# A change to a kernel

A Trainium2 kernel in Tile. Each change is traced through the code before it is run; then its result is given, and at the end why.

## The inputs

From the reference program:

~~~python
D_MODEL = 1024
BATCH = 1
SEQ = 1024
DEPTH = 2
HEAD_DIM = 64
DIFF_HEADS = D_MODEL // (4 * HEAD_DIM)
FOX_HEADS = D_MODEL // (2 * HEAD_DIM)
DIFF_QK = DIFF_HEADS * 2 * HEAD_DIM
DIFF_V = DIFF_HEADS * 2 * HEAD_DIM
FOX_QK = FOX_HEADS * HEAD_DIM
FOX_V = FOX_HEADS * HEAD_DIM
ATTN_IN_SPLIT = (DIFF_QK, DIFF_QK, DIFF_V, FOX_QK, FOX_QK, FOX_V, FOX_HEADS)
ATTN_IN_WIDTH = sum(ATTN_IN_SPLIT)
ATTN_OUT_WIDTH = DIFF_V + FOX_V
Q_BLOCK = 128
FORGET_BIAS_INIT = 3.0
RNN_BLOCK_W = 128
RNN_WIDTH = (4 * D_MODEL // 3) // RNN_BLOCK_W * RNN_BLOCK_W
RNN_BLOCKS = RNN_WIDTH // RNN_BLOCK_W
CONV_WIDTH = 4
RG_C = 8.0
D_FF = 4 * D_MODEL
PLE_DIM = 256
N_ATTN_LAYERS = (DEPTH + 1) // 2
N_REC_LAYERS = DEPTH // 2
NORM_EPS = 1e-6
SUBLN_EPS = 1e-5
kernel_name = "hybrid_diff_fox_rglru_block"
~~~

The reference program's inputs, by name, type and shape:

~~~text
x: float32 [1, 1024, 1024]
p: float32 [2, 1, 1024, 256]
ln_mix_pre: float32 [2, 1024]
ln_mix_post: float32 [2, 1024]
ln_mlp_pre: float32 [2, 1024]
ln_mlp_post: float32 [2, 1024]
mlp_w_up: float32 [2, 1024, 4096]
mlp_w_down: float32 [2, 4096, 1024]
ple_w_proj: float32 [2, 256, 1024]
ple_norm: float32 [2, 1024]
ple_w_gate: float32 [2, 1024, 1024]
attn_w_in: float32 [1, 1024, 3080]
attn_b_forget: float32 [1, 8]
attn_w_out: float32 [1, 1024, 1024]
diff_lambda_q1: float32 [1, 64]
diff_lambda_k1: float32 [1, 64]
diff_lambda_q2: float32 [1, 64]
diff_lambda_k2: float32 [1, 64]
diff_subln: float32 [1, 128]
rec_w_in: float32 [1, 1024, 2560]
rec_conv_w: float32 [1, 4, 1280]
rec_conv_b: float32 [1, 1280]
rec_wx: float32 [1, 10, 128, 128]
rec_bx: float32 [1, 1280]
rec_wa: float32 [1, 10, 128, 128]
rec_ba: float32 [1, 1280]
rec_a_param: float32 [1, 1280]
rec_w_out: float32 [1, 1280, 1024]
~~~

## The kernel

This version passes the check below.

~~~python
import math
from contextlib import ExitStack
import concourse.bass as bass
import concourse.tile as tile
from concourse import bass_utils, mybir
from concourse.masks import make_identity
from concourse._compat import with_exitstack
F32 = mybir.dt.float32
F32R = mybir.dt.float32r
BF16 = mybir.dt.bfloat16
AF = mybir.ActivationFunctionType
ALU = mybir.AluOpType
PSUM = bass.MemoryType.PSUM
DRAM = bass.MemoryType.DRAM
P = 128
S = 1024
D = 1024
NT = S // P
KB = D // P
HD = 64
DH = 4
FH = 8
PD = 256
FF = 4096
RW = 1280
RB = RW // P
EPS = 1e-6
SUB_EPS = 1e-5
LAM_INIT = 0.8 - 0.6 * math.exp(-0.3 * 0)
NEG = -1.0e30
BIG = 3.0e38
WE = 1056
@with_exitstack
def tile_hybrid_trunk(
    ctx: ExitStack,
    tc: tile.TileContext,
    x, p, ln_mix_pre, ln_mix_post, ln_mlp_pre, ln_mlp_post, mlp_w_up, mlp_w_down,
    ple_w_proj, ple_norm, ple_w_gate, attn_w_in, attn_b_forget, attn_w_out,
    diff_lambda_q1, diff_lambda_k1, diff_lambda_q2, diff_lambda_k2, diff_subln,
    rec_w_in, rec_conv_w, rec_conv_b, rec_wx, rec_bx, rec_wa, rec_ba,
    rec_a_param, rec_w_out,
    out,
    stop_after=None,
):
    nc = tc.nc
    def f32(ap):
        return ap.bitcast(F32)
    const = ctx.enter_context(tc.tile_pool(name="const", bufs=1))
    dram = ctx.enter_context(tc.tile_pool(name="dram", bufs=1, space=DRAM))
    upool = ctx.enter_context(tc.tile_pool(name="upool", bufs=1))
    wpool = ctx.enter_context(tc.tile_pool(name="wpool", bufs=3))
    ps = ctx.enter_context(tc.tile_pool(name="ps", bufs=2, space=PSUM))
    ident = const.tile([P, P], F32, name="ident")
    make_identity(nc, ident)
    nhalf = const.tile([P, 1], F32, name="nhalf")
    nc.vector.memset(nhalf, -0.5)
    onesm = const.tile([P, P], F32, name="onesm")
    nc.vector.memset(onesm, 1.0 / P)
    one1 = const.tile([P, 1], F32, name="one1")
    nc.vector.memset(one1, 1.0)
    u_h = [upool.tile([P, KB, 512], F32R, name=f"uh{t}") for t in range(2)]
    u_l = [upool.tile([P, KB, 512], F32R, name=f"ul{t}") for t in range(2)]
    hD = [dram.tile([P, D], F32, name=f"hD{t}") for t in range(NT)]
    eD = [[dram.tile([P, D], F32, name=f"eD{l}_{t}") for t in range(NT)] for l in range(2)]
    def mm_bank(i=0):
        return ps.tile([P, 512], F32, name="mm" if i % 2 == 0 else "tp")
    def split(dst_h, dst_l, src):
        nc.scalar.copy(out=dst_h, in_=src)
        nc.vector.tensor_tensor(out=dst_l, in0=src, in1=f32(dst_h), op=ALU.subtract)
    class W:
        pass
    wslots = [(wpool, "wA", 3)] * 3
    wcount = [0]
    def stage(src, a, n):
        raw = wpool.tile([P, WE], F32, name="wraw", bufs=2)
        pool, tag, nb = wslots[wcount[0] % len(wslots)]
        wcount[0] += 1
        wh = pool.tile([P, WE], F32R, name=tag + "h", bufs=nb)
        wl = pool.tile([P, WE], F32R, name=tag + "l", bufs=nb)
        tot = a * n
        nc.sync.dma_start(out=raw[:, :tot].rearrange("p (a n) -> p a n", n=n), in_=src)
        split(wh[:, :tot], wl[:, :tot], raw[:, :tot])
        w = W()
        w.h = wh[:, :tot].rearrange("p (a n) -> p a n", n=n)
        w.l = wl[:, :tot].rearrange("p (a n) -> p a n", n=n)
        return w
    def stage_k(wap, k0, nk, c0, ncol):
        src = wap[k0 * P:(k0 + nk) * P, c0:c0 + ncol].rearrange("(k q) c -> q k c", q=P)
        return stage(src, nk, ncol)
    def stage_row(wap, r0):
        return stage_k(wap, r0, 1, 0, D)
    def mm3(dst, lh, ll, rh, rl, start, stop):
        nc.tensor.matmul(dst, lh, rh, start=start, stop=False)
        nc.tensor.matmul(dst, lh, rl, start=False, stop=False)
        nc.tensor.matmul(dst, ll, rh, start=False, stop=stop)
    def feat_group(dst, w, th):
        for kb in range(KB):
            mm3(dst, w.h[:, kb, :], w.l[:, kb, :], u_h[th][:, kb, :], u_l[th][:, kb, :],
                kb == 0, kb == KB - 1)
    def tok_group(dst, tb, pick, nkb=KB, lhs=None):
        th, j = divmod(tb, 4)
        sl = slice(j * P, (j + 1) * P)
        for kb in range(nkb):
            if kb < KB:
                lh, ll = u_h[th][:, kb, sl], u_l[th][:, kb, sl]
            else:
                lh, ll = lhs(kb, th, sl)
            rh, rl = pick(kb)
            mm3(dst, lh, ll, rh, rl, kb == 0, kb == nkb - 1)
    def rms(small, junk, src, n=D, eps=EPS):
        ss = small.tile([P, 1], F32, name="ss", bufs=4)
        nc.scalar.activation(out=junk, in_=src, func=AF.Square, accum_out=ss)
        ms = small.tile([P, 1], F32, name="ms", bufs=4)
        nc.gpsimd.tensor_scalar(out=ms, in0=ss, scalar1=1.0 / n, scalar2=eps,
                                op0=ALU.mult, op1=ALU.add)
        rs = small.tile([P, 1], F32, name="rs", bufs=4)
        nc.gpsimd.tensor_tensor(out=rs, in0=ms, in1=nhalf, op=ALU.pow)
        return rs
    def scale_gain(dst, src, rs, g):
        nc.vector.scalar_tensor_tensor(out=dst, in0=src, scalar=rs, in1=g,
                                       op0=ALU.mult, op1=ALU.mult)
    def to_u(tb, n):
        th, j = divmod(tb, 4)
        for hf in range(2):
            tp = ps.tile([P, 512], F32, name="tp")
            for q in range(4):
                kb = hf * 4 + q
                nc.tensor.transpose(tp[:, q * P:(q + 1) * P], n[:, kb * P:(kb + 1) * P], ident)
            dh = u_h[th][:, hf * 4:(hf + 1) * 4, j * P:(j + 1) * P]
            dl = u_l[th][:, hf * 4:(hf + 1) * 4, j * P:(j + 1) * P]
            split(dh, dl, tp.rearrange("p (k t) -> p k t", t=P))
    pend = []
    def to_u_later(tb, n):
        pend.append((tb, n))
    def need_u(tbs):
        todo = [q for q in pend if q[0] in tbs]
        pend[:] = [q for q in pend if q[0] not in tbs]
        for tb, n in todo:
            to_u(tb, n)
    def bcast_row(dst, row):
        nc.sync.dma_start(out=dst, in_=row.broadcast_to(list(dst.shape)))
    def log_sigmoid(dst, z, work, nm):
        shp = list(z.shape)
        def t(n):
            return work.tile(shp, F32, name=f"{nm}_{n}")
        az, e, d, t1, t2, acc = t("az"), t("e"), t("d"), t("t1"), t("t2"), t("acc")
        nc.vector.scalar_tensor_tensor(out=az, in0=z, scalar=-1.0, in1=z, op0=ALU.mult, op1=ALU.max)
        nc.scalar.activation(out=e, in_=az, func=AF.Exp, scale=-1.0)
        nc.vector.tensor_scalar(out=d, in0=e, scalar1=2.0, scalar2=None, op0=ALU.add)
        nc.vector.reciprocal(out=d, in_=d)
        nc.vector.tensor_tensor(out=t1, in0=e, in1=d, op=ALU.mult)
        nc.vector.tensor_tensor(out=t2, in0=t1, in1=t1, op=ALU.mult)
        nc.vector.memset(acc, 1.0 / 17.0)
        for k in range(15, 0, -2):
            nc.vector.tensor_tensor(out=acc, in0=acc, in1=t2, op=ALU.mult)
            nc.vector.tensor_scalar(out=acc, in0=acc, scalar1=1.0 / k, scalar2=None, op0=ALU.add)
        nc.vector.tensor_tensor(out=acc, in0=acc, in1=t1, op=ALU.mult)
        nc.vector.tensor_scalar(out=d, in0=z, scalar1=0.0, scalar2=None, op0=ALU.min)
        nc.vector.scalar_tensor_tensor(out=dst, in0=acc, scalar=-2.0, in1=d, op0=ALU.mult, op1=ALU.add)
    cols = const.tile([P, 81], F32, name="cols")
    lsp = const.tile([P, RB], F32, name="lsp")
    nlsp = const.tile([P, RB], F32, name="nlsp")
    bfg = const.tile([P, FH], F32, name="bfg")
    neglam = const.tile([P, 1], F32, name="neglam")
    CW, CB, BX, BA, AP_, SUB = 0, 40, 50, 60, 70, 80
    def setup_small(work):
        rows = work.tile([81, P], F32, name="rows")
        nc.sync.dma_start(out=rows[0:40, :], in_=rec_conv_w[0].rearrange("j (n q) -> (j n) q", q=P))
        for off, ap in ((CB, rec_conv_b), (BX, rec_bx), (BA, rec_ba), (AP_, rec_a_param)):
            nc.sync.dma_start(out=rows[off:off + RB, :], in_=ap[0].rearrange("(n q) -> n q", q=P))
        nc.sync.dma_start(out=rows[80:81, :], in_=diff_subln)
        tp = ps.tile([P, 512], F32, name="tp")
        nc.tensor.transpose(tp[:, 0:81], rows, ident[0:81, 0:81])
        nc.scalar.copy(out=cols, in_=tp[:, 0:81])
        log_sigmoid(lsp, cols[:, AP_:AP_ + RB], work, "la")
        nc.vector.tensor_scalar(out=lsp, in0=lsp, scalar1=8.0, scalar2=None, op0=ALU.mult)
        nc.vector.tensor_scalar(out=nlsp, in0=lsp, scalar1=-1.0, scalar2=None, op0=ALU.mult)
        nc.vector.tensor_scalar(out=cols[:, SUB:SUB + 1], in0=cols[:, SUB:SUB + 1],
                                scalar1=1.0 - LAM_INIT, scalar2=None, op0=ALU.mult)
        bcast_row(bfg, attn_b_forget)
        lv = work.tile([P, 4, HD], F32, name="lv")
        for i, ap in enumerate((diff_lambda_q1, diff_lambda_k1, diff_lambda_q2, diff_lambda_k2)):
            bcast_row(lv[:, i, :], ap)
        ls = work.tile([P, 2], F32, name="ls")
        pr = work.tile([P, HD], F32, name="pr")
        for i in range(2):
            nc.vector.tensor_tensor_reduce(out=pr, in0=lv[:, 2 * i, :], in1=lv[:, 2 * i + 1, :],
                                           scale=1.0, scalar=0.0, op0=ALU.mult, op1=ALU.add,
                                           accum_out=ls[:, i:i + 1])
        nc.scalar.activation(out=ls, in_=ls, func=AF.Exp)
        nc.vector.tensor_tensor(out=neglam, in0=ls[:, 1:2], in1=ls[:, 0:1], op=ALU.subtract)
        nc.vector.tensor_scalar(out=neglam, in0=neglam, scalar1=-LAM_INIT, scalar2=None, op0=ALU.add)
    def ple_setup(layer, work, pt_tag=("pt", 2), ph_tag="pth_", pl_tag="ptl_", hl_bufs=2, e_tag=("erow", 2)):
        wt, g_ = [], []
        def one(tb):
            if not wt:
                raw = wpool.tile([P, WE], F32, name="wraw", bufs=2)
                g_.append(raw[:, 0:D])
                bcast_row(g_[0], ple_norm[layer:layer + 1, :])
                wt.extend(stage_row(ple_w_proj[layer], r) for r in range(2))
            pt = work.tile([P, PD], F32, name=pt_tag[0], bufs=pt_tag[1])
            nc.sync.dma_start(out=pt, in_=p[layer, 0, tb * P:(tb + 1) * P, :])
            tp = ps.tile([P, 512], F32, name="tp")
            for q in range(2):
                nc.tensor.transpose(tp[:, q * P:(q + 1) * P], pt[:, q * P:(q + 1) * P], ident)
            ph = work.tile([P, PD], F32R, name=ph_tag, bufs=hl_bufs)
            pl = work.tile([P, PD], F32R, name=pl_tag, bufs=hl_bufs)
            split(ph, pl, tp[:, 0:PD])
            acc = ps.tile([P, D], F32, name="sc")
            for nh in range(2):
                cs = slice(nh * 512, (nh + 1) * 512)
                for k in range(2):
                    ks = slice(k * P, (k + 1) * P)
                    mm3(acc[:, cs], ph[:, ks], pl[:, ks], wt[k].h[:, 0, cs], wt[k].l[:, 0, cs],
                        k == 0, k == 1)
            e = work.tile([P, D], F32, name=e_tag[0], bufs=e_tag[1])
            rs = rms(work, e, acc)
            scale_gain(e, acc, rs, g_[0])
            nc.sync.dma_start(out=eD[layer][tb], in_=e)
        return one
    def mixer_attention():
        qD = [dram.tile([P, S], F32, name=f"qD{b}") for b in range(8)]
        kD = [dram.tile([P, S], F32, name=f"kD{b}") for b in range(8)]
        vD = [dram.tile([S, 256], F32, name=f"vD{b}") for b in range(4)]
        oD = [dram.tile([P, S], F32, name=f"oD{b}") for b in range(8)]
        offs = [P * (q * (q + 1)) // 2 for q in range(NT + 1)]
        frD = dram.tile([FH, offs[NT]], F32, name="frD")
        w_in = attn_w_in[0]
        with ExitStack() as cx:
            at = cx.enter_context(tc.tile_pool(name="at", bufs=1))
            zt = at.tile([P, NT, FH], F32, name="zt")
            def feat_tile(c0, dst, scale):
                ws = []
                def group(th):
                    if not ws:
                        ws.append(stage_k(w_in, 0, KB, c0, P))
                    acc = mm_bank()
                    need_u(range(th * 4, th * 4 + 4))
                    feat_group(acc, ws[0], th)
                    st = at.tile([P, 512], F32, name="st", bufs=2)
                    nc.scalar.mul(out=st, in_=acc, mul=scale)
                    nc.sync.dma_start(out=dst[:, th * 512:(th + 1) * 512], in_=st)
                return [lambda th=th: group(th) for th in range(2)]
            def tok_chunk(c0, dst, extra=0):
                n = 256 + extra
                ws = []
                def group(tb):
                    if not ws:
                        ws.extend(stage_k(w_in, 4 * i, 4, c0, n) for i in range(2))
                    acc = mm_bank()
                    need_u([tb])
                    tok_group(acc[:, 0:n], tb,
                              lambda kb: (ws[kb // 4].h[:, kb % 4, :], ws[kb // 4].l[:, kb % 4, :]))
                    st = at.tile([P, 512], F32, name="st", bufs=2)
                    nc.scalar.copy(out=st[:, 0:256], in_=acc[:, 0:256])
                    nc.sync.dma_start(out=dst[tb * P:(tb + 1) * P, :], in_=st[:, 0:256])
                    if extra:
                        nc.vector.tensor_tensor(out=zt[:, tb, :], in0=acc[:, 256:n], in1=bfg, op=ALU.add)
                return [lambda tb=tb: group(tb) for tb in range(NT)]
            def load_dup(src, m):
                d = at.tile([P, S], F32, name="dup", bufs=3)
                for hf in range(2):
                    nc.sync.dma_start(out=d[hf * HD:(hf + 1) * HD, :], in_=src[m * HD:(m + 1) * HD, :])
                return d
            def load_map(blk, m):
                kd = load_dup(kD[blk], m)
                kh = at.tile([P, S], F32R, name="kh", bufs=3)
                kl = at.tile([P, S], F32R, name="kl", bufs=3)
                nc.scalar.copy(out=kh, in_=kd)
                nc.gpsimd.tensor_tensor(out=kl, in0=kd, in1=f32(kh), op=ALU.subtract)
                qd = load_dup(qD[blk], m)
                qs = at.tile([P, S], F32R, name="qs", bufs=3)
                nc.scalar.copy(out=qs, in_=qd)
                nc.gpsimd.tensor_tensor(out=qs[HD:P, :], in0=qd[HD:P, :], in1=f32(qs[HD:P, :]),
                                        op=ALU.subtract)
                return kh, kl, qs
            def load_v(c, c0):
                vr = at.tile([P, NT, P], F32, name="dup", bufs=3)
                nc.sync.dma_start(out=vr, in_=vD[c].rearrange("(k q) e -> q k e", q=P)[:, :, c0:c0 + P])
                return vr
            def softmax(mp, qb, bias):
                kh, kl, qs = mp
                w = (qb + 1) * P
                sps = ps.tile([P, D], F32, name="sc")
                ql = qs[:, qb * P:(qb + 1) * P]
                for c0 in range(0, w, 512):
                    c1 = min(w, c0 + 512)
                    nc.tensor.matmul(sps[:, c0:c1], ql, kh[:, c0:c1], start=True, stop=False)
                    nc.tensor.matmul(sps[:, c0:c1], ql, kl[:, c0:c1], start=False, stop=True)
                sn = at.tile([P, S], F32, name="sn", bufs=5)
                nm = at.tile([P, 1], F32, name="nm", bufs=6)
                nc.vector.tensor_tensor_reduce(out=sn[:, :w], in0=sps[:, :w], in1=bias, scale=-1.0,
                                               scalar=BIG, op0=ALU.add, op1=ALU.min, accum_out=nm)
                z = at.tile([P, 1], F32, name="z", bufs=6)
                nc.scalar.activation(out=sn[:, :w], in_=sn[:, :w], func=AF.Exp, scale=-1.0,
                                     bias=nm, accum_out=z)
                r = at.tile([P, 1], F32, name="r", bufs=6)
                nc.vector.reciprocal(out=r, in_=z)
                return sn, r
            def attend(g, prob, av, terms):
                def turn(i):
                    tp = ps.tile([P, 512], F32, name="tp")
                    n = 512 if i < g else 384
                    blocks = [(2 * i, 0, 0), (2 * i, 1, 1), (2 * i + 1, 0, 2), (2 * i + 1, 1, 3)]
                    if i == g:
                        blocks = [(2 * i, 0, 0), (2 * i, 1, 1), (2 * i + 1, 1, 2)]
                    for kb, j, pos in blocks:
                        nc.tensor.transpose(tp[:, pos * P:(pos + 1) * P],
                                            prob[j][:, kb * P:(kb + 1) * P], ident)
                    th = at.tile([P, 512], F32R, name="pth", bufs=3)
                    tl = at.tile([P, 512], F32R, name="ptl", bufs=3)
                    split(th[:, :n], tl[:, :n], tp[:, :n])
                    return th, tl
                def product(i, pt):
                    for kk in range(2):
                        kb = 2 * i + kk
                        full = not (i == g and kk == 1)
                        rc = slice(kk * 256, kk * 256 + (256 if full else P))
                        oc = slice(0, 256) if full else slice(P, 256)
                        for t, (lh, which) in enumerate(terms):
                            nc.tensor.matmul(av[:, oc], lh[:, kb, :], pt[which][:, rc],
                                             start=(kb == 0 and t == 0),
                                             stop=(kb == 2 * g + 1 and t == len(terms) - 1))
                prev = turn(0)
                for i in range(1, g + 1):
                    cur = turn(i)
                    product(i - 1, prev)
                    prev = cur
                product(g, prev)
            class Diff:
                def __init__(self, h):
                    self.h = h
                def load(self):
                    h = self.h
                    self.bias = at.tile([P, S], F32, name="bias", bufs=2)
                    slope = 2.0 ** (-8.0 * (h + 1) / DH)
                    nc.gpsimd.iota(self.bias, pattern=[[1, S]], base=-(S - P), channel_multiplier=-1,
                                   allow_small_or_imprecise_dtypes=True)
                    nc.vector.tensor_scalar(out=self.bias, in0=self.bias, scalar1=slope, scalar2=None,
                                            op0=ALU.mult)
                    nc.gpsimd.affine_select(out=self.bias, in_=self.bias, pattern=[[-1, S]],
                                            compare_op=ALU.is_ge, fill=NEG, base=S - P,
                                            channel_multiplier=1)
                    self.mp = [load_map(h, m) for m in range(2)]
                    vr = load_v(h // 2, (h % 2) * P)
                    self.vh = at.tile([P, NT, P], F32R, name="vh")
                    self.vl = at.tile([P, NT, P], F32R, name="vl")
                    split(self.vh, self.vl, vr)
                def scores(self, g):
                    prob = []
                    for j in range(2):
                        qb = 2 * g + j
                        w = (qb + 1) * P
                        b = self.bias[:, S - w:S]
                        p0, r0 = softmax(self.mp[0], qb, b)
                        p1, r1 = softmax(self.mp[1], qb, b)
                        c1 = at.tile([P, 1], F32, name="c1", bufs=4)
                        nc.vector.tensor_tensor(out=c1, in0=r1, in1=neglam, op=ALU.mult)
                        nc.scalar.mul(out=p0[:, :w], in_=p0[:, :w], mul=r0)
                        nc.vector.scalar_tensor_tensor(out=p0[:, :w], in0=p1[:, :w], scalar=c1,
                                                       in1=p0[:, :w], op0=ALU.mult, op1=ALU.add)
                        prob.append(p0)
                    return prob
                def values(self, g, prob):
                    h = self.h
                    av = mm_bank()[:, 0:256]
                    attend(g, prob, av, [(self.vh, 0), (self.vh, 1), (self.vl, 0)])
                    o = at.tile([P, 256], F32, name="ot", bufs=2)
                    nc.scalar.copy(out=o, in_=av)
                    def norm():
                        tq = ps.tile([P, 512], F32, name="tp")
                        for j in range(2):
                            nc.tensor.transpose(tq[:, j * P:(j + 1) * P], o[:, j * P:(j + 1) * P], ident)
                        oq = at.tile([P, 256], F32, name="oq", bufs=2)
                        for j in range(2):
                            js = slice(j * P, (j + 1) * P)
                            rs = rms(at, oq[:, js], tq[:, js], n=P, eps=SUB_EPS)
                            nc.vector.tensor_scalar(out=oq[:, js], in0=tq[:, js], scalar1=rs, scalar2=None,
                                                    op0=ALU.mult)
                        def back():
                            tb_ = ps.tile([P, 512], F32, name="tp")
                            for j in range(2):
                                nc.tensor.transpose(tb_[:, j * P:(j + 1) * P], oq[:, j * P:(j + 1) * P], ident)
                            of = at.tile([P, 256], F32, name="of", bufs=2)
                            nc.scalar.mul(out=of, in_=tb_[:, 0:256], mul=cols[:, SUB:SUB + 1])
                            nc.sync.dma_start(out=oD[h][:, g * 256:(g + 1) * 256], in_=of)
                        later.append(back)
                    later.append(norm)
            class Fox:
                def __init__(self, h, direct):
                    self.h, self.direct = h, direct
                def load(self):
                    pr, s = divmod(self.h, 2)
                    self.pr, self.s = pr, s
                    self.mn, self.lw = ((slice(0, HD), slice(HD, P)) if s == 0 else
                                        (slice(HD, P), slice(0, HD)))
                    self.mp = load_map(4 + pr, s)
                    vr = load_v(2 + pr // 2, (pr % 2) * P)
                    self.vs = at.tile([P, NT, P], F32R, name="vh" if s == 0 else "vl")
                    split(self.vs[:, :, self.mn], self.vs[:, :, self.lw], vr[:, :, s * HD:(s + 1) * HD])
                def scores(self, g):
                    prob = []
                    for j in range(2):
                        qb = 2 * g + j
                        w = (qb + 1) * P
                        b = at.tile([P, S], F32, name="bias", bufs=2)
                        nc.sync.dma_start(out=b[:, :w],
                                          in_=frD[self.h:self.h + 1, offs[qb]:offs[qb] + w].broadcast_to([P, w]))
                        nc.gpsimd.affine_select(out=b[:, w - P:w], in_=b[:, w - P:w], pattern=[[-1, P]],
                                                compare_op=ALU.is_ge, fill=NEG, base=0,
                                                channel_multiplier=1)
                        pq, r = softmax(self.mp, qb, b[:, :w])
                        nc.vector.tensor_scalar(out=pq[:, :w], in0=pq[:, :w], scalar1=r, scalar2=None,
                                                op0=ALU.mult)
                        prob.append(pq)
                    return prob
                def values(self, g, prob):
                    mn, lw = self.mn, self.lw
                    av = mm_bank()[:, 0:256]
                    attend(g, prob, av, [(self.vs, 0), (self.vs, 1)])
                    tmp = at.tile([P, 256], F32, name="ot", bufs=2)
                    nc.scalar.copy(out=tmp[mn, :], in_=av[lw, :])
                    o = at.tile([P, 256], F32, name="of", bufs=2)
                    nc.vector.tensor_tensor(out=o[mn, :], in0=av[mn, :], in1=tmp[mn, :], op=ALU.add)
                    if self.direct:
                        th, cc = divmod(g, 2)
                        cs = slice(cc * 256, (cc + 1) * 256)
                        split(u_h[th][mn, 4 + self.pr, cs], u_l[th][mn, 4 + self.pr, cs], o[mn, :])
                    else:
                        nc.sync.dma_start(out=oD[4 + self.pr][mn, g * 256:(g + 1) * 256], in_=o[mn, :])
            def forget_bias():
                lf = at.tile([P, NT, FH], F32, name="lf")
                log_sigmoid(lf, zt, at, "lf")
                fr = at.tile([P, S], F32, name="dup", bufs=3)
                tp = ps.tile([P, D], F32, name="sc")
                for tb in range(NT):
                    nc.tensor.transpose(tp[0:FH, tb * P:(tb + 1) * P], lf[:, tb, :], ident)
                nc.scalar.copy(out=fr[0:FH, :], in_=tp[0:FH, :])
                cum = at.tile([P, S], F32, name="dup", bufs=3)
                nc.vector.tensor_tensor_scan(out=cum[0:FH, :], data0=one1[0:FH, :].to_broadcast([FH, S]),
                                             data1=fr[0:FH, :], initial=0.0, op0=ALU.mult, op1=ALU.add)
                for qb in range(NT):
                    w = (qb + 1) * P
                    rel = at.tile([P, S], F32, name="sn", bufs=5)
                    nc.vector.tensor_scalar(out=rel[0:FH, :w], in0=cum[0:FH, :w], scalar1=-1.0,
                                            scalar2=cum[0:FH, qb * P:qb * P + 1], op0=ALU.mult, op1=ALU.add)
                    nc.sync.dma_start(out=frD[:, offs[qb]:offs[qb] + w], in_=rel[0:FH, :w])
            def reload():
                for b in (0, 1, 2, 3, 6, 7, 4):
                    t = at.tile([P, S], F32, name="dup", bufs=3)
                    nc.sync.dma_start(out=t, in_=oD[b])
                    for th in range(2):
                        cs = slice(th * 512, (th + 1) * 512)
                        split(u_h[th][:, b, :], u_l[th][:, b, :], t[:, cs])
            def feats(blk):
                c = blk * P if blk < 4 else 1536 + (blk - 4) * P
                return feat_tile(c, qD[blk], HD ** -0.5), feat_tile(c + 512, kD[blk], 1.0)
            order = [0, 1, 2, 3, 6, 7, 4, 5]
            heads = {b: [Diff(b)] if b < 4 else [Fox(2 * (b - 4) + s, b == 5) for s in range(2)]
                     for b in order}
            vchunk = {0: (1024, 0, 0), 2: (1280, 1, 0), 6: (2816, 3, FH), 4: (2560, 2, 0)}
            def block_work(blk):
                q, k = feats(blk)
                w = q + k
                if blk in vchunk:
                    c0, i, ex = vchunk[blk]
                    v = tok_chunk(c0, vD[i], extra=ex)
                    w = (v + [forget_bias] + w) if ex else (w + v)
                return w
            q, k = feats(0)
            c0, i, ex = vchunk[0]
            for f in [q[0], k[0], q[1], k[1]] + tok_chunk(c0, vD[i]):
                f()
            ple = ple_setup(0, at, ("st", 2), "pth", "ptl", 3, ("dup", 3))
            work_of = {b: block_work(order[n + 1]) if n + 1 < len(order) else
                       [lambda tb=tb: ple(tb) for tb in range(NT)] for n, b in enumerate(order)}
            units = [(b, hd, g) for b in order for hd in heads[b] for g in range(4)]
            left = {b: len([1 for u in units if u[0] == b]) for b in order}
            later = []
            loaded = set()
            def ensure(hd):
                if id(hd) not in loaded:
                    loaded.add(id(hd))
                    hd.load()
            ensure(units[0][1])
            probs = {0: units[0][1].scores(0)}
            for i, (blk, hd, g) in enumerate(units):
                work = work_of[blk]
                def fill(frac):
                    k = math.ceil(len(work) / max(1, left[blk] - 1) * frac)
                    for _ in range(min(k, len(work))):
                        work.pop(0)()
                if left[blk] == 1:
                    fill(1e9)
                if i + 1 < len(units):
                    _, nhd, ng = units[i + 1]
                    ensure(nhd)
                    probs[i + 1] = nhd.scores(ng)
                fill(0.5)
                run, later[:] = later[:], []
                for f in run:
                    f()
                hd.values(g, probs.pop(i))
                fill(1.0)
                left[blk] -= 1
                if blk == 5 and left[blk] == 7:
                    reload()
    def mixer_recurrent(hyD):
        w_in = rec_w_in[0]
        HALO = 3
        with ExitStack() as cx:
            rp = cx.enter_context(tc.tile_pool(name="rp", bufs=1))
            g1 = ple_setup(1, rp)
            def col(off, n):
                return cols[:, off + n:off + n + 1]
            for c in range(RB // 2):
                blks = (2 * c, 2 * c + 1)
                ys, xcs, xhs, gxs, gas, a_s = {}, {}, {}, {}, {}, {}
                wxr = {n: stage_k(w_in, 0, KB, RW + n * P, P) for n in blks}
                xrs = {n: rp.tile([P, HALO + S], F32, name="xr", bufs=2) for n in blks}
                order = [(n, th) for th in range(2) for n in blks] if c == 0 else \
                        [(n, th) for n in blks for th in range(2)]
                for n, th in order:
                    if th == 0:
                        nc.vector.memset(xrs[n][:, 0:HALO], 0.0)
                    need_u(range(th * 4, th * 4 + 4))
                    acc = mm_bank(th)
                    feat_group(acc, wxr[n], th)
                    nc.scalar.copy(out=xrs[n][:, HALO + th * 512:HALO + (th + 1) * 512], in_=acc)
                for n in blks:
                    xr = xrs[n]
                    xc = rp.tile([P, S], F32, name="xc", bufs=2)
                    nc.scalar.activation(out=xc, in_=xr[:, HALO:HALO + S], func=AF.Identity,
                                         scale=col(CW + 3 * RB, n), bias=col(CB, n))
                    for j in range(3):
                        nc.vector.scalar_tensor_tensor(out=xc, in0=xr[:, j:j + S], scalar=col(CW + j * RB, n),
                                                       in1=xc, op0=ALU.mult, op1=ALU.add)
                    xcs[n] = xc
                    xh = rp.tile([P, S], F32R, name="xh", bufs=2)
                    xl = rp.tile([P, S], F32R, name="xl", bufs=2)
                    split(xh, xl, xc)
                    xhs[n] = (xh, xl)
                for n in blks:
                    w = stage_k(w_in, 0, KB, n * P, P)
                    y = rp.tile([P, S], F32, name="y", bufs=3)
                    for th in range(2):
                        acc = mm_bank(th)
                        feat_group(acc, w, th)
                        nc.scalar.activation(out=y[:, th * 512:(th + 1) * 512], in_=acc,
                                             func=AF.Gelu_apprx_tanh)
                    ys[n] = y
                    wg = wpool.tile([P, WE], F32, name="wraw", bufs=2)
                    nc.sync.dma_start(out=wg[:, 0:P], in_=rec_wx[0, n])
                    nc.sync.dma_start(out=wg[:, P:2 * P], in_=rec_wa[0, n])
                    wgh = rp.tile([P, 2 * P], F32R, name="wgh", bufs=2)
                    wgl = rp.tile([P, 2 * P], F32R, name="wgl", bufs=2)
                    split(wgh, wgl, wg[:, 0:2 * P])
                    gx = rp.tile([P, S], F32, name="gx", bufs=3)
                    ga = rp.tile([P, S], F32, name="ga", bufs=2)
                    xh, xl = xhs[n]
                    for i, (dst, boff) in enumerate(((gx, BX), (ga, BA))):
                        acc = ps.tile([P, D], F32, name="sc")
                        ks = slice(i * P, (i + 1) * P)
                        for th in range(2):
                            cs = slice(th * 512, (th + 1) * 512)
                            mm3(acc[:, cs], wgh[:, ks], wgl[:, ks], xh[:, cs], xl[:, cs], True, True)
                        nc.scalar.activation(out=dst, in_=acc, func=AF.Sigmoid, bias=col(boff, n))
                    gxs[n], gas[n] = gx, ga
                for n in blks:
                    a = rp.tile([P, S], F32, name="a", bufs=2)
                    nc.scalar.activation(out=a, in_=gas[n], func=AF.Exp, scale=lsp[:, n:n + 1])
                    nc.scalar.activation(out=gas[n], in_=gas[n], func=AF.Tanh, scale=nlsp[:, n:n + 1])
                    a_s[n] = a
                    m2 = rp.tile([P, S], F32, name="m2", bufs=1)
                    nc.scalar.activation(out=m2, in_=a, func=AF.Square)
                    nc.vector.scalar_tensor_tensor(out=gas[n], in0=m2, scalar=1.0, in1=gas[n],
                                                   op0=ALU.add, op1=ALU.mult)
                    nc.vector.tensor_tensor(out=gxs[n], in0=gxs[n], in1=xcs[n], op=ALU.mult)
                for n in blks:
                    nc.scalar.activation(out=gas[n], in_=gas[n], func=AF.Sqrt)
                    nc.vector.memset(gas[n][:, 0:1], 1.0)
                    nc.vector.tensor_tensor(out=gxs[n], in0=gxs[n], in1=gas[n], op=ALU.mult)
                    hs = rp.tile([P, S], F32, name="hs", bufs=2)
                    nc.vector.tensor_tensor_scan(out=hs, data0=a_s[n], data1=gxs[n], initial=0.0,
                                                 op0=ALU.mult, op1=ALU.add)
                    nc.vector.tensor_tensor(out=hs, in0=hs, in1=ys[n], op=ALU.mult)
                    nc.sync.dma_start(out=hyD[n], in_=hs)
            for tb in range(NT):
                g1(tb)
    class Main:
        def __init__(self, mp):
            self.mp = mp
            self.acc = [mp.tile([P, D], F32, name=f"acc{t}") for t in range(NT)]
            wslots.extend([(mp, "wB", 2)] * 2)
        def gain(self, row):
            g = self.mp.tile([P, D], F32, name="gain", bufs=2)
            bcast_row(g, row)
            return g
        def hrow(self, src=None):
            t = self.mp.tile([P, D], F32, name="hrow", bufs=4)
            if src is not None:
                nc.sync.dma_start(out=t, in_=src)
            return t
        def post(self, tb, g, src):
            h = self.hrow(src)
            junk = self.mp.tile([P, 512], F32, name="r", bufs=2).bitcast(BF16)
            a = self.acc[tb]
            rs = rms(self.mp, junk, a)
            scale_gain(a, a, rs, g)
            nc.vector.tensor_tensor(out=h, in0=h, in1=a, op=ALU.add)
            return h
        def pre(self, tb, g, h):
            a = self.acc[tb]
            rs = rms(self.mp, a, h)
            scale_gain(a, h, rs, g)
            to_u_later(tb, a)
        def tok_product(self, wap, nkb, evac, lhs=None):
            for nh in range(2):
                w = [stage_k(wap, 2 * i, 2, nh * 512, 512) for i in range(nkb // 2)]
                for tb in range(NT):
                    acc = mm_bank(tb)
                    if nh == 0:
                        need_u([tb])
                    tok_group(acc, tb, lambda kb: (w[kb // 2].h[:, kb % 2, :], w[kb // 2].l[:, kb % 2, :]),
                              nkb, lhs)
                    if nh == 1:
                        need_u(range(0, tb - 1))
                    evac(tb, nh, acc)
        def mlp(self, layer, done):
            NSC = FF // 512
            for c in range(NSC):
                hid, ws = {}, {}
                order = [(fb, th) for fb in range(4) for th in range(2)]
                if c == 0:
                    order = [(0, 0), (1, 0), (0, 1), (1, 1)] + order[4:]
                for fb, th in order:
                    if fb not in ws:
                        ws[fb] = stage_k(mlp_w_up[layer], 0, KB, c * 512 + fb * P, P)
                    if c == 0:
                        need_u(range(th * 4, th * 4 + 4))
                    acc = mm_bank(th)
                    feat_group(acc, ws[fb], th)
                    r = self.mp.tile([P, 512], F32, name="r", bufs=2)
                    hh = self.mp.tile([P, 512], F32R, name="hh", bufs=8)
                    hl = self.mp.tile([P, 512], F32R, name="hl", bufs=8)
                    nc.scalar.activation(out=r, in_=acc, func=AF.Relu)
                    nc.scalar.activation(out=hh, in_=r, func=AF.Square)
                    nc.vector.tensor_tensor(out=acc, in0=r, in1=r, op=ALU.mult)
                    nc.vector.tensor_tensor(out=hl, in0=acc, in1=f32(hh), op=ALU.subtract)
                    hid[fb, th] = (hh, hl)
                wd = [stage_row(mlp_w_down[layer], c * 4 + k) for k in range(4)]
                for tb in range(NT):
                    th, j = divmod(tb, 4)
                    sl = slice(j * P, (j + 1) * P)
                    acc = ps.tile([P, D], F32, name="sc")
                    for nh in range(2):
                        cs = slice(nh * 512, (nh + 1) * 512)
                        for k in range(4):
                            hh, hl = hid[k, th]
                            mm3(acc[:, cs], hh[:, sl], hl[:, sl], wd[k].h[:, 0, cs], wd[k].l[:, 0, cs],
                                k == 0, k == 3)
                    if c == 0:
                        nc.vector.tensor_copy(out=self.acc[tb], in_=acc)
                    else:
                        nc.vector.tensor_tensor(out=self.acc[tb], in0=acc, in1=self.acc[tb], op=ALU.add)
                    if c == NSC - 1:
                        need_u(range(0, tb - 1))
                        done(tb)
        def mlp_and_ple(self, layer, last):
            g1 = self.gain(ln_mlp_post[layer:layer + 1, :])
            def after_mlp(tb):
                h = self.post(tb, g1, hD[tb])
                nc.sync.dma_start(out=hD[tb], in_=h)
                to_u_later(tb, h)
            self.mlp(layer, after_mlp)
            g2 = None if last else self.gain(ln_mix_pre[layer + 1:layer + 2, :])
            def gate(tb, nh, acc):
                cs = slice(nh * 512, (nh + 1) * 512)
                a = self.acc[tb]
                e = self.mp.tile([P, 512], F32, name="hh", bufs=8)
                h = self.mp.tile([P, 512], F32, name="hl", bufs=8)
                nc.sync.dma_start(out=e, in_=eD[layer][tb][:, cs])
                nc.sync.dma_start(out=h, in_=hD[tb][:, cs])
                sg = self.mp.tile([P, 512], F32, name="r", bufs=2)
                nc.scalar.activation(out=sg, in_=acc, func=AF.Sigmoid)
                nc.vector.tensor_tensor(out=e, in0=e, in1=sg, op=ALU.mult)
                nc.vector.tensor_tensor(out=a[:, cs], in0=h, in1=e, op=ALU.add)
                if last:
                    nc.sync.dma_start(out=out[0, tb * P:(tb + 1) * P, cs], in_=a[:, cs])
                elif nh == 1:
                    nc.sync.dma_start(out=hD[tb], in_=a)
                    n = self.hrow()
                    rs = rms(self.mp, n, a)
                    scale_gain(n, a, rs, g2)
                    to_u_later(tb, n)
            self.tok_product(ple_w_gate[layer], KB, gate)
        def mix_out(self, layer, wap, nkb, src, lhs=None):
            g1 = self.gain(ln_mix_post[layer:layer + 1, :])
            g2 = self.gain(ln_mlp_pre[layer:layer + 1, :])
            def after(tb, nh, acc):
                nc.scalar.copy(out=self.acc[tb][:, nh * 512:(nh + 1) * 512], in_=acc)
                if nh == 1:
                    h = self.post(tb, g1, src(tb))
                    nc.sync.dma_start(out=hD[tb], in_=h)
                    self.pre(tb, g2, h)
            self.tok_product(wap, nkb, after, lhs=lhs)
    with tc.tile_pool(name="start", bufs=1) as sp:
        g = sp.tile([P, D], F32, name="g0")
        xts = [sp.tile([P, D], F32, name=f"xt{t}") for t in range(NT)]
        for tb in range(NT):
            nc.sync.dma_start(out=xts[tb], in_=x[0, tb * P:(tb + 1) * P, :])
            if tb == 0:
                bcast_row(g, ln_mix_pre[0:1, :])
        for tb in range(NT):
            n = sp.tile([P, D], F32, name="xn", bufs=3)
            rs = rms(sp, n, xts[tb])
            scale_gain(n, xts[tb], rs, g)
            to_u(tb, n)
        setup_small(sp)
    mixer_attention()
    with tc.tile_pool(name="main0", bufs=1) as mp:
        m = Main(mp)
        m.mix_out(0, attn_w_out[0], KB, lambda tb: x[0, tb * P:(tb + 1) * P, :])
        m.mlp_and_ple(0, False)
        del wslots[3:]
    hyD = [dram.tile([P, S], F32, name=f"hyD{n}") for n in range(RB)]
    mixer_recurrent(hyD)
    with tc.tile_pool(name="main1", bufs=1) as mp:
        m = Main(mp)
        extra = {}
        for n in range(RB):
            t = m.hrow(hyD[n])
            for th in range(2):
                cs = slice(th * 512, (th + 1) * 512)
                if n < KB:
                    split(u_h[th][:, n, :], u_l[th][:, n, :], t[:, cs])
                else:
                    hh = mp.tile([P, 512], F32R, name="hh", bufs=8)
                    hl = mp.tile([P, 512], F32R, name="hl", bufs=8)
                    split(hh, hl, t[:, cs])
                    extra[n, th] = (hh, hl)
        m.mix_out(1, rec_w_out[0], RB, lambda tb: hD[tb],
                  lhs=lambda kb, th, sl: (extra[kb, th][0][:, sl], extra[kb, th][1][:, sl]))
        m.mlp_and_ple(1, True)
_INS = ['x', 'p', 'ln_mix_pre', 'ln_mix_post', 'ln_mlp_pre', 'ln_mlp_post', 'mlp_w_up', 'mlp_w_down',
        'ple_w_proj', 'ple_norm', 'ple_w_gate', 'attn_w_in', 'attn_b_forget', 'attn_w_out',
        'diff_lambda_q1', 'diff_lambda_k1', 'diff_lambda_q2', 'diff_lambda_k2', 'diff_subln',
        'rec_w_in', 'rec_conv_w', 'rec_conv_b', 'rec_wx', 'rec_bx', 'rec_wa', 'rec_ba',
        'rec_a_param', 'rec_w_out']
_OUTS = [((1, 1024, 1024), 'float32')]
def kernel(**inputs):
    import numpy as _np
    import concourse.bacc as _bacc
    import concourse.tile as _tile
    from concourse import mybir as _mybir
    from concourse.bass_utils import run_bass_kernel_spmd as _run
    nc = _bacc.Bacc("TRN2", target_bir_lowering=False, num_devices=1)
    arrays, args = {}, []
    for name in _INS:
        a = _np.ascontiguousarray(inputs[name])
        arrays[f"in_{name}_dram"] = a
        args.append(nc.dram_tensor(f"in_{name}_dram", a.shape, _mybir.dt.from_np(a.dtype), kind="ExternalInput").ap())
    for i, (shape, dtype) in enumerate(_OUTS):
        dt = _mybir.dt.from_np(_np.dtype(dtype))
        args.append(nc.dram_tensor(f"out_{i}_dram", shape, dt, kind="ExternalOutput").ap())
    with _tile.TileContext(nc) as tc:
        tile_hybrid_trunk(tc, *args)
    r = _run(nc, [arrays], core_ids=[0])
    got = tuple(r.results[0][f"out_{i}_dram"] for i in range(len(_OUTS)))
    return got[0]
~~~

## The check

Each version is built for the chip and then run in the instruction-level simulator with its race detector on. The run must end, and the outputs must be finite and agree with the reference within bounds. A version can fail by a data race, a semaphore race, a deadlock, NaN or inf, wrong values, a read of memory that it has not written, or a refusal by the build. The simulator fills memory that was never written with NaN and refuses most reads of bytes that still belong to an earlier tile. Tile gives a tile its slot at its first write; tiles of one tag take their slots in the order in which the code first writes them, while other ready work may be reordered; a deadlock over slots is found when the kernel is built.

## Change 1, to the kernel above

~~~diff
--- before.py
+++ after.py
@@ -328,8 +328,8 @@
                     prev = cur
                 product(g, prev)
             class Diff:
-                def __init__(self, h):
-                    self.h = h
+                def __init__(self, h, direct):
+                    self.h, self.direct = h, direct
                 def load(self):
                     h = self.h
                     self.bias = at.tile([P, S], F32, name="bias", bufs=2)
@@ -381,14 +381,23 @@
                             tb_ = ps.tile([P, 512], F32, name="tp")
                             for j in range(2):
                                 nc.tensor.transpose(tb_[:, j * P:(j + 1) * P], oq[:, j * P:(j + 1) * P], ident)
-                            of = at.tile([P, 256], F32, name="of", bufs=2)
-                            nc.scalar.mul(out=of, in_=tb_[:, 0:256], mul=cols[:, SUB:SUB + 1])
-                            nc.sync.dma_start(out=oD[h][:, g * 256:(g + 1) * 256], in_=of)
+                            sub = cols[:, SUB:SUB + 1]
+                            if self.direct:
+                                th, cc = divmod(g, 2)
+                                cs = slice(cc * 256, (cc + 1) * 256)
+                                dh, dl = u_h[th][:, h, cs], u_l[th][:, h, cs]
+                                nc.scalar.mul(out=dh, in_=tb_[:, 0:256], mul=sub)
+                                nc.vector.scalar_tensor_tensor(out=dl, in0=tb_[:, 0:256], scalar=sub, in1=f32(dh),
+                                                               op0=ALU.mult, op1=ALU.subtract)
+                            else:
+                                of = at.tile([P, 256], F32, name="of", bufs=2)
+                                nc.scalar.mul(out=of, in_=tb_[:, 0:256], mul=sub)
+                                nc.sync.dma_start(out=oD[h][:, g * 256:(g + 1) * 256], in_=of)
                         later.append(back)
                     later.append(norm)
             class Fox:
-                def __init__(self, h, direct):
-                    self.h, self.direct = h, direct
+                def __init__(self, h):
+                    self.h = h
                 def load(self):
                     pr, s = divmod(self.h, 2)
                     self.pr, self.s = pr, s
@@ -422,12 +431,7 @@
                     nc.scalar.copy(out=tmp[mn, :], in_=av[lw, :])
                     o = at.tile([P, 256], F32, name="of", bufs=2)
                     nc.vector.tensor_tensor(out=o[mn, :], in0=av[mn, :], in1=tmp[mn, :], op=ALU.add)
-                    if self.direct:
-                        th, cc = divmod(g, 2)
-                        cs = slice(cc * 256, (cc + 1) * 256)
-                        split(u_h[th][mn, 4 + self.pr, cs], u_l[th][mn, 4 + self.pr, cs], o[mn, :])
-                    else:
-                        nc.sync.dma_start(out=oD[4 + self.pr][mn, g * 256:(g + 1) * 256], in_=o[mn, :])
+                    nc.sync.dma_start(out=oD[4 + self.pr][mn, g * 256:(g + 1) * 256], in_=o[mn, :])
             def forget_bias():
                 lf = at.tile([P, NT, FH], F32, name="lf")
                 log_sigmoid(lf, zt, at, "lf")
@@ -446,7 +450,7 @@
                                             scalar2=cum[0:FH, qb * P:qb * P + 1], op0=ALU.mult, op1=ALU.add)
                     nc.sync.dma_start(out=frD[:, offs[qb]:offs[qb] + w], in_=rel[0:FH, :w])
             def reload():
-                for b in (0, 1, 2, 3, 6, 7, 4):
+                for b in (4, 5, 6, 7, 0, 1, 2):
                     t = at.tile([P, S], F32, name="dup", bufs=3)
                     nc.sync.dma_start(out=t, in_=oD[b])
                     for th in range(2):
@@ -455,21 +459,21 @@
             def feats(blk):
                 c = blk * P if blk < 4 else 1536 + (blk - 4) * P
                 return feat_tile(c, qD[blk], HD ** -0.5), feat_tile(c + 512, kD[blk], 1.0)
-            order = [0, 1, 2, 3, 6, 7, 4, 5]
-            heads = {b: [Diff(b)] if b < 4 else [Fox(2 * (b - 4) + s, b == 5) for s in range(2)]
+            order = [6, 7, 4, 5, 0, 1, 2, 3]
+            heads = {b: [Diff(b, b == 3)] if b < 4 else [Fox(2 * (b - 4) + s) for s in range(2)]
                      for b in order}
-            vchunk = {0: (1024, 0, 0), 2: (1280, 1, 0), 6: (2816, 3, FH), 4: (2560, 2, 0)}
+            vchunk = {6: (2816, 3, FH), 4: (2560, 2, 0), 0: (1024, 0, 0), 2: (1280, 1, 0)}
             def block_work(blk):
                 q, k = feats(blk)
                 w = q + k
                 if blk in vchunk:
                     c0, i, ex = vchunk[blk]
-                    v = tok_chunk(c0, vD[i], extra=ex)
-                    w = (v + [forget_bias] + w) if ex else (w + v)
+                    w = w + tok_chunk(c0, vD[i], extra=ex)
                 return w
-            q, k = feats(0)
-            c0, i, ex = vchunk[0]
-            for f in [q[0], k[0], q[1], k[1]] + tok_chunk(c0, vD[i]):
+            q, k = feats(6)
+            c0, i, ex = vchunk[6]
+            v = tok_chunk(c0, vD[i], extra=ex)
+            for f in v + [forget_bias] + q + k:
                 f()
             ple = ple_setup(0, at, ("st", 2), "pth", "ptl", 3, ("dup", 3))
             work_of = {b: block_work(order[n + 1]) if n + 1 < len(order) else
@@ -503,8 +507,12 @@
                 hd.values(g, probs.pop(i))
                 fill(1.0)
                 left[blk] -= 1
-                if blk == 5 and left[blk] == 7:
+                if blk == 3 and left[blk] == 2:
                     reload()
+            for _ in range(2):
+                run, later[:] = later[:], []
+                for f in run:
+                    f()
     def mixer_recurrent(hyD):
         w_in = rec_w_in[0]
         HALO = 3
@@ -763,7 +771,7 @@
     for i, (shape, dtype) in enumerate(_OUTS):
         dt = _mybir.dt.from_np(_np.dtype(dtype))
         args.append(nc.dram_tensor(f"out_{i}_dram", shape, dt, kind="ExternalOutput").ap())
-    with _tile.TileContext(nc) as tc:
+    with _tile.TileContext(nc, schedule_with_timeline_sim=True) as tc:
         tile_hybrid_trunk(tc, *args)
     r = _run(nc, [arrays], core_ids=[0])
     got = tuple(r.results[0][f"out_{i}_dram"] for i in range(len(_OUTS)))
~~~

### Trace

1. Hunks in diff order.
- `Diff.__init__` gains `direct`; `back()` gets a direct branch writing `u_h/u_l[th][:, h, cs]` from PSUM tag `tp`, and keeps `of` otherwise.
- `Fox` loses `direct`; its `values` always stores to `oD[4 + self.pr]`.
- `reload` list becomes (4,5,6,7,0,1,2), tag `dup`.
- `order` becomes [6,7,4,5,0,1,2,3], with `Diff(b, b == 3)`.
- `block_work` loses the forget branch; the prologue is block 6: `v + [forget_bias] + q + k`.
- The reload trigger becomes `blk == 3 and left[blk] == 2`; a two-round flush of `later` follows the loop.
- `TileContext` gets `schedule_with_timeline_sim=True`.

2. Are the direct operands legal? `nc.scalar.mul(out=dh, in_=tb_[:, 0:256], mul=sub)` reads PSUM [128,256] fp32, writes F32R in SBUF, and takes a [128,1] scale, as the old `of` line did. The Vector line has `in0=tb_` in PSUM, `in1=f32(dh)` in SBUF and `scalar=sub` in SBUF. The Trainium skill allows a VectorE instruction one tensor input from PSUM, and there is one here. All operands start at partition 0. The result is tb·sub − dh, the low part in the sign that `split` uses. For g=0,1,2,3, `divmod(g, 2)` gives (0,0),(0,1),(1,0),(1,1), with `cs` of 0:256 or 256:512, so all 1024 tokens of u block 3 are covered once.

3. Does anything still need projection input u when it is overwritten? Readers are `feat_group` and `tok_group`. Block 3's features sit in `work_of[2]`, and `if left[blk] == 1: fill(1e9)` empties that list in block 2's last unit. `work_of[3]` holds only `ple`, which reads `p`, `ple_norm` and `ple_w_proj`. The first u write is `reload()` after block 3's g=1, and `back` for g=0 comes in the g=2 iteration. All u reads precede these in code, and Tile's access tracking orders the writes after them.

4. Is `oD[2]` complete at `reload`? Block 2 g=3 appends `norm` at its end. Block 3 g=0 runs that norm, which appends `back`. Block 3 g=1 runs `back`, storing columns 768:1024, before its own `values`. Then `left[3]` goes 4→3→2 and `reload` follows. A threshold of 3 would have been too early; 2 is right. `oD[4..7]` get both 64-row halves from s=0 and s=1 for all four g, far earlier. `oD[0]` and `oD[1]` are complete too.

5. The tail: entering the g=3 iteration `later` is [back1, norm2]. Running them leaves [back2], and `values` makes it [back2, norm3]. The first flush round runs back2 and norm3, leaving [back3]; the second runs back3. Block 3 is whole before `mix_out`. The reload list plus 3 covers kb 0 to 7, so no stale projection block remains.

6. Inputs in the new order. Columns: diff q at 0, k at 512, v at 1024; fox q at 1536, k at 2048, v at 2560, gates 3072:3080. The prologue's v chunk starts at 2816 with n=264, ending at 3080; 4·264 = 1056 = `WE`. It fills `vD[3]` and `zt`, then `forget_bias` writes `frD`, all before `units[0][1].scores(0)`. `bfg` comes from `setup_small`.
- Fox blocks 6,7 have pr=2,3, giving `vD[3]`; blocks 4,5 use `vD[2]`, made in `work_of[7]`.
- Diff 0,1 use `vD[0]`, made in `work_of[5]`; Diff 2,3 use `vD[1]`, made in `work_of[1]`.
Each is drained by `fill(1e9)` before the next block's `ensure`.

7. Slots at the new Fox→Diff boundary: can it lock? In the last unit of block 5, Diff(0).`load` writes `vh` and `vl` (one slot each) before that unit's `values`. The old `vh` belongs to s=0, whose values are already emitted. The old `vl` is held by s=1 until the g=3 products. Those need `prob`, emitted one unit earlier, plus `pth`, `ptl`, `tp` and `mm`. None waits on the new `vl`; only `vr`, one of three `dup` slots, sits waiting. Tile may schedule the ready products meanwhile, so there is no cycle.

8. `sn` has five slots: two Fox probabilities live, then p0, p1, with p1 released before the second pair, giving a peak of 2+1+2 = 5. This fits. `bias` has two: the last Fox score already consumed its bias, and a Diff holds one. `kh`, `kl`, `qs` have three: old scores are emitted before the new maps load.

9. PLE now runs beside Diff rather than Fox. It shares `ss`, `ms`, `rs` (four slots) with `norm`; each of these is consumed within its own call. `pth`/`ptl` have three slots, and PLE items fall between `attend` calls, never inside one. `reload` takes seven `dup` tiles through three slots, each freed by its two splits, whose u readers are earlier. PLE's `e` frees after its store. With four units the fills still empty the list before g=3. `g_` holds one `wraw` while the two row stages use the other, and no further stage occurs in block 3.

10. Prologue weights: v holds two `wA` slots, q takes the third, and k waits for v's products, which are emitted earlier. `forget_bias` uses `dup` and `sn` before any head load, so those are free. No new tag or larger tile appears, so space is unchanged.

11. `schedule_with_timeline_sim=True` is a builder option whose body is not printed. It is taken as a scheduling choice; dependency edges still come from tile accesses. The residual risk is a different instruction order meeting a tight tag such as `vl` or `sn`, and steps 7 and 8 show no cycle on those.

12. Weighing: the riskiest new access is the overwrite of u during block 3 by `reload` and the direct `back`. It is closed by `fill(1e9)` at block 2's last unit, and `left[blk] == 2` closes the `oD[2]` read. The two-round flush closes the final columns. No fault was found; the remaining doubt lies with the scheduler option. The version is expected to pass.

Verdict before the run: it passes the check (chance of passing: 83 in 100).

### Result

The version passed the check.

## Why change 1 passed

A near version deadlocked:

~~~text
DeadlockException: Deadlock detected!
Tile wAh_565 (needed by I-568, InstTensorCopy from kernel.py::68) is waiting for a slot of tag 'wAh' (without tag= or offset=, a tile's tag is its name) of pool 'wpool' (bufs=3); all of that tag's slots are held by wAh_403, wAh_409, wAh_531.
Tile wraw_1038 (needed by I-1041, InstDMACopy from kernel.py::81) is waiting for a slot of tag 'wraw' (without tag= or offset=, a tile's tag is its name) of pool 'wpool' (bufs=2); all of that tag's slots are held by wraw_564, wraw_922.
If the tiles on a line above must be live at the same time, raise bufs= for their tag or give some of them another tag.
[cut]
~~~

From that version to this one:

~~~diff
--- before.py
+++ after.py
@@ -474,5 +474,5 @@
             c0, i, ex = vchunk[6]
             v = tok_chunk(c0, vD[i], extra=ex)
-            for f in v[0:4] + [q[0], k[0]] + v[4:8] + [forget_bias, q[1], k[1]]:
+            for f in v + [forget_bias] + q + k:
                 f()
             ple = ple_setup(0, at, ("st", 2), "pth", "ptl", 3, ("dup", 3))
@@ -508,5 +508,5 @@
                 fill(1.0)
                 left[blk] -= 1
-                if blk == 3 and left[blk] == 3:
+                if blk == 3 and left[blk] == 2:
                     reload()
             for _ in range(2):
~~~

The easiest place to break was the prologue's use of `wA`, which has three slots. `tok_chunk` stages two weights, kept until `v[7]`; `q[0]` stages the third; `k[0]` asks for a fourth.

Here the order is `for f in v + [forget_bias] + q + k:`. All eight v groups stand before `k[0]`, so nothing ahead of k's stage depends on k, and v's slots come free.

The near version ran `v[0:4] + [q[0], k[0]] + v[4:8] + [forget_bias, q[1], k[1]]`. Its message shows `wAh_565` waiting while `wAh_403`, `wAh_409` and `wAh_531` hold every slot: likely k's weight behind v's two and q's. The v pair is released only after `v[4:8]`, and q's after `q[1]`. Each of those groups takes its accumulator from `mm_bank()`, tag `mm`, after `k[0]` in code. By Tile's first-write order within a tag they cannot pass `k[0]`'s accumulator, which waits for `wAh_565`. The `wraw_1038` line likely follows: `wraw_564`, likely k's raw tile, cannot be released.

The rule comes from the check's statement on first writes; the message confirms full slots. The near version's earlier reload, `left[blk] == 3`, is not needed for this deadlock.

On a chip. No chip run of this version is shown, and a pass in the simulator leaves that open.

The trace in hindsight. Step 10 decided it: v holds two `wA` slots, q the third, and k waits for products emitted earlier; the near version breaks exactly that. The step did not name the `mm` order that closes the cycle. Step 4's count holds: at three left, block 2's last `back` has not been issued, so `oD[2]` columns 768:1024 would not yet be stored. No run reached that fault, since the near version stopped at the build (not run). The pass settles step 11's guess about `schedule_with_timeline_sim=True`, an option whose body is not printed, and the slot doubts of steps 7 to 9, for this build and the simulator only.

To carry over. When groups that share a weight tag are interleaved, count the weights live at each new stage, and where they fill the tag's slots, check that a group releasing one of them comes before the staged group in every other shared tag, such as the accumulator's.
